# A change to a kernel

A Trainium2 kernel in raw Bass. Each change is traced through the code before it is run; then its result is given, and at the end why.

## The inputs

From the reference program:

~~~python
D_MODEL = 1024
BATCH = 1
SEQ = 512
DEPTH = 1
GRID_W = 64
CTX_LEN = 256
MIX_WIDTH = D_MODEL
RWKV_WIDTH = MIX_WIDTH // 2
HEAD_SIZE = 64
RWKV_HEADS = RWKV_WIDTH // HEAD_SIZE
FNET_WIDTH = MIX_WIDTH - RWKV_WIDTH
FNET_GROUPS = 8
FNET_GROUP_W = FNET_WIDTH // FNET_GROUPS
DECAY_LORA = 64
ICLR_LORA = 64
GATE_LORA = 128
N_DIR = 2
SHIFT_WIDTH = 3 * RWKV_WIDTH + N_DIR * (DECAY_LORA + ICLR_LORA + GATE_LORA)
IN_WIDTH = SHIFT_WIDTH + FNET_WIDTH
N_EXPERTS = 32
TOP_K = 4
D_FF = D_MODEL
SWIGLU_LIMIT = 7.0
SWIGLU_ALPHA = 1.702
EXPERT_BLOCK = 128
DEEPNORM_ALPHA = (2.0 * DEPTH) ** 0.25
DEEPNORM_BETA = (8.0 * DEPTH) ** -0.25
LN_EPS = 1e-5
GN_EPS = 64e-5
DEPTH_2 = 2
HEAD_DIM = 64
Q_BLOCK = 128
ROPE_THETA = 10000.0
EPS = 1e-6
NSA_HEADS = 8
NSA_KV_GROUPS = 2
NSA_CMP_LEN = 32
NSA_CMP_STRIDE = 16
NSA_CMP_HIDDEN = 128
NSA_SEL_LEN = 64
NSA_SEL_TOPK = 16
NSA_WINDOW = 512
FORCE_SCORE = 1e9
NSA_WIDTH = NSA_HEADS * HEAD_DIM
NSA_KV_WIDTH = NSA_KV_GROUPS * HEAD_DIM
def setup_inputs(seed=0):
    out = dict(first_inputs(seed))
    for name, value in second_inputs(seed + 1).items():
        if name != "x":
            out[name + "_2"] = value
    return out
def setup_inputs(seed=0):
    import zlib
    import numpy as np
    out = dict(_drawn_inputs(seed))
    spreads = {}
    factors = {'c_ctx': 2.88,
     'b_ada': 3.591,
     'w2_decay': 8.0,
     'a0': 3.39,
     'a2_iclr': 3.948,
     'r_k': 7.457,
     'k_k': 5.135,
     'k_a': 5.708,
     'gn_g': 8.0,
     'gn_b': 8.0,
     'b_fno': 8.0,
     'b_router': 8.0,
     'b1': 8.0,
     'b2': 8.0,
     'norm_g_2': 3.075,
     'mem_norm_g_2': 8.0,
     'nsa_q_norm_2': 8.0,
     'nsa_k_norm_2': 8.0,
     'cmp_pe_k_2': 8.0,
     'cmp_pe_v_2': 4.24,
     'fox_q_norm_2': 8.0,
     'fox_k_norm_2': 8.0,
     'mem_q_norm_2': 8.0,
     'mem_k_norm_2': 8.0}
    for name, (base, spread) in spreads.items():
        noise = np.random.default_rng([zlib.crc32(name.encode()), seed]).standard_normal(out[name].shape)
        drawn = base * np.exp(spread * noise) if base else spread * noise
        out[name] = __import__('jax').numpy.asarray(drawn.astype(out[name].dtype))
    for name, factor in factors.items():
        out[name] = (out[name] * factor).astype(out[name].dtype)
    return out
~~~

## The kernel

This version passes the check below. Parts that the changes do not touch are left out, as marked.

~~~python
from contextlib import ExitStack, contextmanager
import numpy as np
import concourse.bass as bass
from concourse import mybir
F32 = mybir.dt.float32
F32R = mybir.dt.float32r
I32 = mybir.dt.int32
U32 = mybir.dt.uint32
ALU = mybir.AluOpType
ACT = mybir.ActivationFunctionType
AX_X = mybir.AxisListType.X
P = 128
# ... lines 13 to 16 left out
TT = SEQ // P
ALLT = SEQ + CTX
TA = ALLT // P
# ... lines 20 to 22 left out
HS = 64
# ... lines 24 to 44 left out
NCMP = 31
# ... lines 46 to 50 left out
def constants():
# ... lines 52 to 85 left out
    ok = (n[None, :] < NCMP) & (n[None, :] * 16 + 31 <= t[:, None])
    def rows(a):
# ... lines 88 to 90 left out
    half = 32
# ... lines 92 to 141 left out
def bc(ap, axis, n):
    ap = ap.unsqueeze(axis)
    shape = list(ap.shape)
    shape[axis] = n
    return ap.to_broadcast(shape)
# ... lines 147 to 174 left out
def front(nc, A, ps, T, Q, ring, first_weights, H, spill):
    S = T["s"]
    nq = 4
    ada_names = [f"ada_in{i}" for i in range(len(ring))]
    with stage(nc, *ada_names, "lat_in", "ctx_in", "tab_in", "col_in", "ln_in", "c_in", "w_first", "sig_ready", "wide_ready", "prod", "part_out",
# ... lines 180 to 189 left out
        groups = [(t, h) for t in range(TA) for h in range(2)]
# ... lines 191 to 211 left out
        def _(act):
# ... lines 213 to 222 left out
            for v, ts in enumerate((slice(0, TT), slice(TT, TA))):
                act.wait_ge(var_ready, v + 1)
                act.activation(mv[:, ts, 1], mv[:, ts, 1], ACT.Sqrt).then_inc(root_ready, 1)
# ... lines 226 to 230 left out
            def part_kept(n):
                act.wait_ge(prod, n + 1)
                if n >= 2:
                    act.wait_ge(cols, n - 1)
# ... lines 235 to 243 left out
            act.wait_ge(turned_out, len(groups))
# ... lines 245 to 257 left out
        def _(dve):
# ... lines 259 to 268 left out
            def rows_scaled(v):
# ... lines 270 to 272 left out
                for t in parts[v]:
                    dve.tensor_scalar(x[:, t, :], x[:, t, :], mv[:, t, 0:1], mv[:, t, 1:2], ALU.subtract, ALU.mult).then_inc(scaled, 1)
# ... lines 275 to 279 left out
            dve.tensor_reduce(Q["sel"][:, :], S("ident").rearrange("p (j q) -> p q j", q=32)[:, 0:2, :], AX_X, ALU.add).then_inc(sel_ready, 1)
# ... lines 281 to 288 left out
            dve.wait_ge(cols, nq)
# ... lines 290 to 295 left out
            dve.wait_ge(turned_out, len(groups))
            for i, (v, k) in enumerate(jobs):
# ... lines 298 to 300 left out
                dve.tensor_tensor(result(v, k, "lo"), h, result(v, k, "hi").bitcast(F32), ALU.subtract).then_inc(lo_done, 1)
# ... lines 302 to 305 left out
        def _(pe):
# ... lines 307 to 321 left out
            def columns(n):
# ... lines 323 to 326 left out
                last.then_inc(cols, 1)
# ... lines 328 to 356 left out
def project_in(nc, A, bank, T, H, ring, whi, wlo, F, rows_out, cleared):
# ... lines 358 to 360 left out
    with stage(nc, *names, "mu_in", "mu_ready", "lat", "ctx", "padded", "kept", "dve_step", "padded_used", "shift_done", "squashed", "w_hi", "w_lo",
# ... lines 362 to 445 left out
        def _(dve):
# ... lines 447 to 449 left out
            def lower_weights(j):
                dve.wait_ge(w_hi, j + 1)
                dve.tensor_tensor(wlo[j // 2 % nb][:, :, (j % 2) * P:(j % 2) * P + P], piece(j), whi[j % 2].bitcast(F32), ALU.subtract).then_inc(w_lo, 1)
# ... lines 453 to 481 left out
def load_head(sp, A, rows, weights, l, c, memt, landed):
    sp.dma_start(rows[:, :, :], memt[l]).then_inc(landed, 16)
# ... lines 484 to 494 left out
def rwkv_prepare(nc, A, ps, T, W, c, memt, kvrows, kv1_in):
    S = T["s"]
# ... lines 497 to 500 left out
    with stage(nc, "low", "sig", "sq_in", "sumsq", "capped", "root", "inverse", "spread", "exp_in", "exps", "rk_ready", "rk_sum",
# ... lines 502 to 504 left out
        groups = [(lambda t: v[:, t * P:(t + 1) * P], W["vrow"][:, ts, :], ts) for ts in parts]
# ... lines 506 to 520 left out
        def _(pe):
# ... lines 522 to 527 left out
            def turn_rows(g):
                src, _, ts = groups[g]
# ... lines 530 to 572 left out
        def _(act):
            def rows_out(g):
                _, dst, ts = groups[g]
                act.wait_ge(turned, g + 1)
                act.activation(dst, ps[:, T_BANKS[g % 4], 0:(ts.stop - ts.start) * P].rearrange("p (a b) -> p a b", b=P), ACT.Copy).then_inc(turned_out, 1)
# ... lines 578 to 590 left out
            for d in range(2):
# ... lines 592 to 594 left out
                act.activation(W["lw"][:, d, :], W["ci"][:, d, :], ACT.Exp, scale=-DECAY).then_inc(act_step, 1)
                act.wait_ge(act_step, d + 1)
                act.activation(W["ci"][:, d, :], W["ci"][:, d, :], ACT.Exp, scale=DECAY).then_inc(exps, 1)
# ... lines 598 to 605 left out
            act.wait_ge(turned_out, len(groups))
        @block.vector
        def _(dve):
            done = Chain(dve, dve_step)
            done(dve.tensor_scalar(W["kk"][:, :], k, par[:, 6:7], None, ALU.mult))
            for d in range(2):
# ... lines 612 to 616 left out
                if d == 0:
                    dve.tensor_tensor(W["e1"][:, d, :], ci, lw, ALU.subtract).then_inc(exp_in, 1)
# ... lines 619 to 626 left out
            dve.reciprocal(W["inv"][:, :], W["inv"][:, :]).then_inc(inverse, 1)
# ... lines 628 to 648 left out
def rwkv_chunks(nc, ps, T, W):
    S = T["s"]
# ... lines 651 to 672 left out
    with stage(nc, "eyes", "scores", "masked", "near", "started", "y_prod", "y_out", "x_prod", "x_out", "t_prod", "t_out", "akv", "akv_out",
# ... lines 674 to 683 left out
        def _(pe):
            def tokens(tt, c2):
                return slice(tt * P + CH * c2, tt * P + CH * c2 + CH)
            def score(g):
                for d in range(2):
# ... lines 689 to 696 left out
                    mm.then_inc(scores, 1)
            def score_context(g):
# ... lines 699 to 707 left out
                mm.then_inc(scores, 1)
# ... lines 709 to 857 left out
        def _(dve):
            done = Chain(dve, dve_step)
            def begin(g):
                if g < LAT:
                    for d in range(2):
                        dve.wait_ge(scores, 2 * g + d + 1)
# ... lines 864 to 868 left out
                else:
                    dve.wait_ge(scores, 2 * LAT + 1)
# ... lines 871 to 916 left out
def load_modulation(sp, A, W, c, ada_in):
    w = A["w_ada"][0].rearrange("(k p) n -> p k n", p=P)
    for q in range(2):
        at = (4 + 2 * c + q) * 512
        for half in range(2):
            sp.dma_start(W["ada"][2 * q + half], w[:, 4 * half:4 * half + 4, at:at + 512]).then_inc(ada_in, 16)
    at = (4 + 2 * c) * 512
    sp.dma_start(W["adab"][:, :], A["b_ada"][:, at:at + 1024]).then_inc(ada_in, 16)
def rwkv_scan(nc, A, ps, T, W, c, memt, kv0_in, ada_in):
# ... lines 926 to 929 left out
    with stage(nc, "zeroed", "moved0", "moved1", "state0", "state1", "seen", "added", "based") as (
# ... lines 931 to 937 left out
        def _(pool):
# ... lines 939 to 944 left out
            rows = W["base"][:, :].rearrange("p (g s) -> p g s", s=P)
            pool.tensor_tensor(rows, rows, bc(T["gnb"][:, c * P:(c + 1) * P], 1, 8), ALU.add).then_inc(based, 1)
# ... lines 947 to 983 left out
    S = T["s"]
# ... lines 985 to 1058 left out
def fourier(nc, A, ps, T, B, Y, memt):
    F = T["b"]
    halves = SEQ // 2
    with stage(nc, "folded", "folded_out", "chan", "chan_out", "pos", "pos_out", "mem_in", "mg_in", "mt", "mt_out", "mean_in", "root", "memt_kept",
# ... lines 1063 to 1098 left out
        def _(pe):
# ... lines 1100 to 1103 left out
            for i in range(2 * TT):
# ... lines 1105 to 1109 left out
                for j in range(4):
                    rows = T["fT"][:, j, :].rearrange("p (h q r) -> p r h q", h=2, r=2)[:, tt // 2, tt % 2, :]
# ... lines 1112 to 1147 left out
def mix_out(nc, A, ps, T, spill, H, K, N, kvrows, mods, mods_kept):
    S = T["s"]
    with stage(nc, "w_in0", "w_in1", "w_in2", "w_in3", "x_in", "gate_in", "mod_in", "row_hi", "row_lo", "hi_done", "lo_done", "prod", "dve_step", "pool_step",
# ... lines 1151 to 1156 left out
        def _(sp):
# ... lines 1158 to 1168 left out
            sp.dma_start(N["shift"][:, :], mods[0, D:2 * D].partition_broadcast(P)).then_inc(mod_in, 16)
# ... lines 1170 to 1174 left out
            done(pool.tensor_tensor(N["both"][:, :], N["bias"][:, :], N["scale"][:, :], ALU.mult))
            done(pool.tensor_tensor(N["shift"][:, :], N["shift"][:, :], N["both"][:, :], ALU.add))
# ... lines 1177 to 1203 left out
        def _(dve):
            done = Chain(dve, dve_step)
            for j in range(4):
                at = slice(2 * j, 2 * j + 2)
                dve.wait_ge(row_hi, j + 1)
                dve.tensor_tensor(H["lo"][:, at, :], T["mixT"][:, at, :], H["hi"][:, at, :].bitcast(F32), ALU.subtract).then_inc(row_lo, 1)
            for q in range(4):
                dve.wait_ge(hi_done, q + 1)
                dve.tensor_tensor(K["lo"][q][:, :, :], K["raw"][q][:, :, :], K["hi"][q][:, :, :].bitcast(F32), ALU.subtract).then_inc(lo_done, 1)
# ... lines 1213 to 1225 left out
            for n in range(2):
                cut = slice(n * 512, (n + 1) * 512)
# ... lines 1228 to 1232 left out
def settle(nc, A, ps, T, R, M, N, spill, rows_in, raw_in, stored, kmt):
    S = T["s"]
# ... lines 1235 to 1238 left out
    with stage(nc, "b_in", "var_ready", "root_ready", "scaled", "normed", "taken", "h_ready", "kept", "saved", "turned", "ht_out", "high", "pool_step",
# ... lines 1240 to 1258 left out
        def _(pool):
# ... lines 1260 to 1268 left out
            for i in (1, 3):
                lo = slice(E * i, E * i + E)
                done(pool.tensor_tensor(M["b12"][lo, :], N["b1r"][lo, :], M["b12"][lo, :].bitcast(F32), ALU.subtract))
        @block.tensor
        def _(pe):
            def turn_rows(t):
# ... lines 1275 to 1277 left out
                for k in range(KD):
                    mm = pe.transpose(ps[:, 2 * (t % 2) + k // 4, (k % 4) * P:(k % 4) * P + P], h[:, t, k * P:(k + 1) * P], S("ident"))
# ... lines 1280 to 1286 left out
            for i in range(2 * LAYERS):
                for j in range(2):
                    for m in range(2):
                        at = (2 * (i % 2) + j) * P
                        mm = pe.transpose(ps[:, 4 + i, (2 * j + m) * P:(2 * j + m + 1) * P], N["kvr"][:, 2 * (i // 2) + m, at:at + P], S("ident"))
# ... lines 1292 to 1313 left out
            for tt in range(TT):
                last = pe.transpose(ps[0:E, 6, tt * P:(tt + 1) * P], R["gates"][:, tt, :], S("ident"))
            last.then_inc(gt_turned, 1)
            pe.wait_ge(listed, 1)
            for j in range(JK):
                for lanes in (slice(0, 64), slice(64, P)):
# ... lines 1320 to 1322 left out
        def _(act):
# ... lines 1324 to 1344 left out
            act.activation(T["g4"][:, :, :], T["g4"][:, :, :], ACT.Exp).then_inc(e4, 1)
# ... lines 1346 to 1350 left out
        def _(dve):
# ... lines 1352 to 1356 left out
            done(dve.reciprocal(mv[:, :, 1], mv[:, :, 1]))
            dve.scalar_tensor_tensor(out=N["minus"][:, :], in0=mv[:, :, 0], scalar=-1.0, in1=mv[:, :, 1], op0=ALU.mult, op1=ALU.mult).then_inc(scaled, 1)
            for t in range(TT):
# ... lines 1360 to 1362 left out
                dve.tensor_tensor(h[:, t, :], h[:, t, :], N["shift"][:, :], ALU.add).then_inc(h_ready, 1)
# ... lines 1364 to 1368 left out
            dve.tensor_tensor(T["g4"][:, :, :], R["m8"][:, :, 0:TOPK], bc(R["m8"][:, :, 0], 2, TOPK), ALU.subtract).then_inc(top, 1)
# ... lines 1370 to 1380 left out
            dve.tensor_reduce(R["sel"][:, :, :], by_expert, AX_X, ALU.add).then_inc(sel, 1)
            dve.wait_ge(e4, 1)
            done(dve.tensor_reduce(R["sum4"][:, :], T["g4"][:, :, :], AX_X, ALU.add))
            done(dve.reciprocal(R["sum4"][:, :], R["sum4"][:, :]))
# ... lines 1385 to 1387 left out
            dve.tensor_reduce(R["gates"][:, :, :], part_by, AX_X, ALU.add).then_inc(gated, 1)
# ... lines 1389 to 1393 left out
            done(dve.tensor_reduce(R["nblk"][:, :], R["over"][:, :, :], AX_X, ALU.add))
# ... lines 1395 to 1399 left out
            done(dve.tensor_reduce(key, pairs, AX_X, ALU.add))
            done(dve.tensor_tensor(place, bc(S("turn"), 2, E), bc(key, 1, E), ALU.is_equal))
            done(dve.tensor_tensor(pairs, place, bc(R["nblk"][:, :], 1, E), ALU.mult))
            done(dve.tensor_reduce(R["nblk"][:, :], pairs, AX_X, ALU.add))
            done(dve.tensor_tensor_scan(key, S("ones")[:, 0:E], R["nblk"][:, :], 0.0, ALU.mult, ALU.add))
            done(dve.tensor_tensor(key, key, R["nblk"][:, :], ALU.subtract))
            done(dve.tensor_tensor(pairs, place.rearrange("p j e -> p e j"), bc(key, 1, E), ALU.mult))
            done(dve.tensor_reduce(R["first"][:, :], pairs, AX_X, ALU.add))
            def chosen(dst, per_token_expert):
                done(dve.tensor_tensor(part, eq, per_token_expert, ALU.mult))
                done(dve.tensor_reduce(dst, R["part"][:, :, :], AX_X, ALU.add))
# ... lines 1411 to 1415 left out
            done(dve.tensor_reduce(R["low"][:, :], R["over"][:, 0:JK, :], AX_X, ALU.add))
# ... lines 1417 to 1424 left out
            done(dve.tensor_reduce(key, pairs, AX_X, ALU.add))
# ... lines 1426 to 1434 left out
def experts(nc, A, ps, T, R, M, raw_in, stored, cleared, gathered, rows_in, rows_out):
    S = T["s"]
# ... lines 1437 to 1441 left out
    with stage(nc, "used", "indexed", "picked", "bias_done", "turned", "x_out", "biased", "mixed", "sig", "acted", "at", "at_out",
# ... lines 1443 to 1502 left out
        def _(pe):
# ... lines 1504 to 1508 left out
            def turn_rows(w):
                pe.wait_ge(gathered, w * 16 + 16)
                for k in range(KD // 2):
                    for half, rows in enumerate((slice(0, HT), slice(HT, P))):
                        o, x, eye = ps[:, TURNED + half, k * HT:(k + 1) * HT], M["xrow"][rows, k * P:(k + 1) * P], S("ident")[rows, rows]
                        mm = pe.transpose(o, x, eye) if k + half else pe.matmul(o, x, eye, start=True, stop=True)
# ... lines 1515 to 1520 left out
            def expert(i, j):
                e = i * EU + j
                with pe.Fori(0, blocks_of(pe, e)) as _:
                    w = now()
                    def piece(s):
                        slot, turn_no = (NP * j + s) % NS, (NP * j + s) // NS
                        pe.wait_ge(raw_in[slot], i * (16 * EU * NP // NS) + (16 * turn_no + 16))
                        for k in range(2):
                            kk = 2 * (s % 4) + k
                            for h in range(2):
                                part = slice(HT * h, HT * h + HT)
# ... lines 1532 to 1537 left out
                    def turn_act(p):
                        pe.wait_ge(acted, 2 * w + p + 1)
                        for i2 in range(2):
                            o, x = ps[:, ROWS_T, (2 * p + i2) * P:(2 * p + i2 + 1) * P], M["arow"][:, p, i2 * P:(i2 + 1) * P]
                            if p:
                                mm = pe.transpose(o, x, S("ident"))
                                continue
                            for part in (slice(0, HT), slice(HT, P)):
                                mm = pe.matmul(o[part, :], x[:, part], S("ident"), start=True, stop=True)
# ... lines 1547 to 1633 left out
def combine(nc, A, ps, T, x, G, spill, rows, rows_out, mods):
    S = T["s"]
    with stage(nc, "x_in", "par_in", "b2_in", "weighed", "summed", "var_ready", "root_ready", "dve_step") as (
# ... lines 1637 to 1645 left out
        def _(pool):
            for j in range(TT * TOPK):
                pool.indirect_dma_start(G["row"][:, j, :], None, rows_out, bass.IndirectOffsetOnAxis(ap=T["slot"][:, j:j + 1], axis=0)).then_inc(rows[j // TOPK], 16)
        @block.tensor
        def _(pe):
            pe.wait_ge(b2_in, 16)
            for tt in range(TT):
                for half in range(2):
                    pe.matmul(ps[:, 2 * tt + half, :], T["gT"][:, tt * P:(tt + 1) * P], G["b2"][:, half * 512:(half + 1) * 512],
                              start=True, stop=False)
            pe.wait_ge(weighed, TT * TOPK)
            for tt in range(TT):
                pe.wait_ge(rows[tt], 16 * TOPK)
                for half in range(2):
                    for k in range(TOPK):
                        mm = pe.matmul(ps[:, 2 * tt + half, :], G["weight"][:, TOPK * tt + k, :],
                                       G["row"][:, TOPK * tt + k, half * 512:(half + 1) * 512], start=False, stop=(k == TOPK - 1))
# ... lines 1663 to 1671 left out
        def _(dve):
# ... lines 1673 to 1685 left out
            def norm(t):
                dve.wait_ge(root_ready, t + 1)
                done(dve.reciprocal(mv[:, t, 1:2], mv[:, t, 1:2]))
                done(dve.tensor_scalar(x[:, t, :], x[:, t, :], mv[:, t, 0:1], mv[:, t, 1:2], ALU.subtract, ALU.mult))
                done(dve.tensor_tensor(x[:, t, :], x[:, t, :], G["gain"][:, :], ALU.mult))
                done(dve.tensor_tensor(x[:, t, :], x[:, t, :], G["bias"][:, :], ALU.add))
            for j in range(TT * TOPK):
                dve.tensor_scalar(G["weight"][:, j, :], S("ident"), T["g4"][:, j // TOPK, j % TOPK:j % TOPK + 1], None, ALU.mult).then_inc(weighed, 1)
# ... lines 1694 to 1698 left out
def project_z(nc, A, l, ps, T, L, x, X, ss, Z, silu, sg, sq, r, hi_t, lo_t, raw, hi, lo):
    S = T["s"]
# ... lines 1701 to 1716 left out
    with stage(nc, *[f"raw_in{i}" for i in range(nr)], "hi_done", "lo_done", "used", "prod", "prod_out", "sig", "silu_out", "mean_in", "root", "dve_step",
# ... lines 1718 to 1738 left out
        def _(pe):
            for t in range(TT):
                pe.wait_ge(h_ready, t + 1)
                for k in range(KD):
                    last = pe.transpose(ps[:, 2 * t + k // 4, (k % 4) * P:(k % 4) * P + P], X["h"][:, t, k * P:(k + 1) * P], S("ident"))
# ... lines 1744 to 1781 left out
        def _(act):
            def high(q):
# ... lines 1784 to 1792 left out
                cut = (slice(None), slice(None), slice(0, width[q // parts]))
# ... lines 1794 to 1826 left out
        def _(dve):
            done = Chain(dve, dve_step)
            def squares(j):
# ... lines 1830 to 1832 left out
                s4 = sq[:, 0:t * h * size].rearrange("p (t h s) -> p t h s", t=t, h=h)
                done(dve.tensor_tensor(s4, v, v, ALU.mult))
                done(dve.tensor_reduce(r[:, 0:t * h].rearrange("p (t h) -> p t h", t=t), s4, AX_X, ALU.add))
                dve.tensor_scalar(r[:, 0:t * h], r[:, 0:t * h], 1.0 / size, RMS_EPS, ALU.mult, ALU.add).then_inc(mean_in, 1)
            def scaled(j):
# ... lines 1838 to 1840 left out
                done(dve.reciprocal(r[:, 0:t * h], r[:, 0:t * h]))
# ... lines 1842 to 1845 left out
            def rope(v):
# ... lines 1847 to 1858 left out
                dve.tensor_tensor(x1, x1, t2, ALU.subtract)
                done(dve.tensor_tensor(x2, x2, t1, ALU.add))
            def low(q):
# ... lines 1862 to 1864 left out
                if q // parts in (0, nrow):
                    for k in range(step):
                        r4, h4, l4 = by_pair(q, k)
                        last = dve.tensor_tensor(l4, r4, h4.bitcast(F32), ALU.subtract)
                    last.then_inc(lo_done, 1)
                    return
                cut = (slice(None), slice(None), slice(0, width[q // parts]))
                dve.tensor_tensor(lo[q % nh][cut], raw[q % nr][cut], hi[q % nh][cut].bitcast(F32), ALU.subtract).then_inc(lo_done, 1)
# ... lines 1873 to 1875 left out
            def low_rows(t):
                dve.wait_ge(row_hi, t + 1)
                at = slice(t * P, (t + 1) * P)
                dve.tensor_tensor(lo_t[:, :, at], turned_tile(t), hi_t[:, :, at].bitcast(F32), ALU.subtract).then_inc(row_lo, 1)
# ... lines 1880 to 1882 left out
            done(dve.reciprocal(ss[:, 0:TT], ss[:, 0:TT]))
# ... lines 1884 to 1910 left out
def compressed(nc, ps, T, L, Z, r, loads):
    S = T["s"]
    s4 = Z["cp"][:, :, :].rearrange("p t (h n) -> p t h n", n=32)
    s3 = Z["cp"][:, :, :].rearrange("p t (h n) -> p (t h) n", n=32)
    groups = [slice(g * HS, (g + 1) * HS) for g in range(2)]
    with stage(nc, "pe_t", "pe_out", "blk", "hid", "sg", "silu", "hid_t", "hid_out", "two", "two_out", "k_mean", "k_root", "k_normed", "kc_t", "kc_out",
               "scores", "shifted", "expd", "probs", "pt", "pt_out", "dve_step", "loaded") as (
            block, pe_t, pe_out, blk, hid, sg, silu, hid_t, hid_out, two, two_out, k_mean, k_root, k_normed, kc_t, kc_out,
            scores, shifted, expd, probs, pt, pt_out, dve_step, loaded):
# ... lines 1920 to 1926 left out
        def _(pe):
            for i in range(2):
                last = pe.transpose(ps[:, 0, i * 32:(i + 1) * 32], L["pe"][:, i, :, :].rearrange("p g d -> p (g d)"), S("ident")[0:32, 0:32])
            last.then_inc(pe_t, 1)
            for l in range(32):
                pe.wait_ge(blk, 2 + 2 * (l // 16))
                for i in range(2):
                    for g, rows in enumerate(groups):
                        at = 32 * (2 * i + g)
                        last = pe.matmul(ps[at:at + 32, 1, 0:P], Z["blk"][rows, i, l, :], L["cw1"](i, l)[rows, :], start=(l == 0), stop=(l == 31))
            last.then_inc(hid, 1)
            pe.wait_ge(silu, 1)
            pe.transpose(ps[:, 2, 0:P], Z["hrow"][:, :], S("ident")).then_inc(hid_t, 1)
            pe.wait_ge(hid_out, 1)
            for g, cols in enumerate(groups):
                pe.matmul(ps[0:32, 5, cols], Z["hid"][:, 0, g, :], L["cw2"][:, 0, :], start=True, stop=True)
                for o in range(4):
                    last = pe.matmul(ps[32 * o:32 * o + 32, 6, cols], Z["hid"][:, 1, g, :], L["cw2"][:, 1, :], start=True, stop=True)
            last.then_inc(two, 1)
            pe.wait_ge(k_normed, 1)
            pe.transpose(ps[:, 7, 0:32], Z["kcr"][:, :], S("ident")[0:32, 0:32]).then_inc(kc_t, 1)
# ... lines 1948 to 1963 stand in the diff
            act.activation(Z["peT"][:, :, :], ps[:, 0, 0:64].rearrange("p (i l) -> p i l", i=2), ACT.Copy).then_inc(pe_out, 1)
            act.wait_ge(hid, 1)
            act.activation(Z["hsg"][:, :], ps[:, 1, 0:P], ACT.Sigmoid).then_inc(sg, 1)
            act.wait_ge(two, 1)
            act.activation(Z["kcr"][:, :], ps[0:32, 5, 0:P], ACT.Copy).then_inc(two_out, 1)
            act.activation(Z["vc"][:, :], ps[:, 6, 0:P], ACT.Copy).then_inc(two_out, 1)
            act.wait_ge(k_mean, 1)
# ... lines 1971 to 1981 stand in the diff
            done(dve.memset(Z["blk"][:, :, :, NCMP:32], 0.0))
            dve.wait_ge(pe_out, 1)
            for half in range(2):
                for i, src in enumerate((Z["kcT"], Z["vcT"])):
                    v = src[:, :].rearrange("p (n s) -> p s n", s=16)
                    at = slice(16 * half, 16 * half + 16)
                    dve.tensor_tensor(Z["blk"][:, i, at, 0:NCMP], v[:, :, half:NCMP + half], bc(Z["peT"][:, i, at], 2, NCMP), ALU.add).then_inc(blk, 1)
            dve.wait_ge(sg, 1)
            dve.tensor_tensor(Z["hrow"][:, :], ps[:, 1, 0:P], Z["hsg"][:, :], ALU.mult).then_inc(silu, 1)
            dve.wait_ge(hid_t, 1)
            dve.tensor_copy(Z["hid"][:, :, :, :], ps[:, 2, 0:P].rearrange("p (i g n) -> p i g n", i=2, g=2)).then_inc(hid_out, 1)
            kc3 = Z["kcr"][:, :].rearrange("p (g s) -> p g s", s=HS)
            sq3 = Z["kcs"][:, :].rearrange("p (g s) -> p g s", s=HS)
            dve.wait_ge(two_out, 1)
            done(dve.tensor_tensor(sq3, kc3, kc3, ALU.mult))
            done(dve.tensor_reduce(r[0:32, 0:2], sq3, AX_X, ALU.add))
            dve.tensor_scalar(r[0:32, 0:2], r[0:32, 0:2], 1.0 / HS, RMS_EPS, ALU.mult, ALU.add).then_inc(k_mean, 1)
            dve.wait_ge(k_root, 1)
# ... lines 2000 to 2022 stand in the diff
    with stage(nc, "scores", "top", "expd", "normed", "pt", "pt_out", "pv", "o_out", "dve_step", "loaded") as (
            block, scores, top, expd, normed, pt, pt_out, pv, o_out, dve_step, loaded):
        @block.sync
        def _(sp):
            for dst, src in loads:
                sp.dma_start(dst, src).then_inc(loaded, 16)
            if loads:
                sp.wait_ge(loaded, 16 * len(loads))
        n = len(units)
        ends = {u["out"]: i for i, u in enumerate(units)}
        starts = {}
        for i, u in enumerate(units):
            starts.setdefault(u["out"], i)
        @block.tensor
        def _(pe):
            def score(i):
                u = units[i]
                banks = [ps[:, (i % 2) * 2 + x, :] for x in range(2)]
                if i >= 2:
                    pe.wait_ge(expd, 2 * (i - 1))
# ... lines 2043 to 2047 left out
                mm.then_inc(scores, 1)
            def turn_probs(i):
                pe.wait_ge(normed, i + 1)
                if i >= 1:
                    pe.wait_ge(pt_out, i)
                for x in range(2):
                    for b in range(units[i]["n"] // P):
                        mm = pe.transpose(ps[:, 4 + x, b * P:(b + 1) * P], Z["p"][:, i % NB, x, b * P:(b + 1) * P], S("ident"))
                mm.then_inc(pt, 1)
            def values(i):
# ... lines 2058 to 2064 left out
                pe.wait_ge(pt_out, i + 1)
# ... lines 2066 to 2081 left out
        def _(act):
            def exponentials(i):
                u = units[i]
                act.wait_ge(top, i + 1)
                if i >= NB:
                    act.wait_ge(pt, i - NB + 1)
                for x in range(2):
                    act.activation(Z["p"][:, i % NB, x, 0:u["n"]], ps[:, (i % 2) * 2 + x, 0:u["n"]], ACT.Exp, bias=Z["nm"][:, i % 4, x:x + 1],
                                   accum_out=Z["sum"][:, i % 4, x:x + 1]).then_inc(expd, 1)
            def turned_out(i):
                u = units[i]
                act.wait_ge(pt, i + 1)
                if i >= 2:
                    act.wait_ge(pv, i - 1)
                act.activation(Z["pT"][:, i % 2, :, 0:u["n"]], ps[:, 4:6, 0:u["n"]], ACT.Copy).then_inc(pt_out, 1)
# ... lines 2097 to 2101 left out
        @block.vector
        def _(dve):
            done = Chain(dve, dve_step)
            def maximum(i):
                u = units[i]
                dve.wait_ge(scores, i + 1)
                done(dve.tensor_reduce(Z["mx"][:, i % 4, :], ps[:, (i % 2) * 2:(i % 2) * 2 + 2, 0:u["n"]], AX_X, ALU.max))
                dve.tensor_scalar(Z["nm"][:, i % 4, :], Z["mx"][:, i % 4, :], -1.0, None, ALU.mult).then_inc(top, 1)
            def normalise(i):
                u = units[i]
                rs = Z["rs"][:, i % 4, :]
                dve.wait_ge(expd, 2 * i + 2)
                done(dve.reciprocal(rs, Z["sum"][:, i % 4, :]))
                if u["gate"] is not None:
                    done(dve.tensor_tensor(rs, rs, u["gate"], ALU.mult))
                for x in range(2):
                    p = Z["p"][:, i % NB, x, 0:u["n"]]
# ... lines 2119 to 2128 stand in the diff
                    o = outs[units[i]["out"]]
                    dve.tensor_tensor(o["to"], o["from"], o["silu"], ALU.mult).then_inc(o_out, 1)
def turn_and_forget(nc, ps, bank, T, Z, L, groups):
    S = T["s"]
    F_BANK = 4
    with stage(nc, "turned", "evac_v", "evac_a", "eased", "sq", "logf", "cum", "blank", "cum_out", "low_out", "dve_step") as (
            block, turned, evac_v, evac_a, eased, sq, logf, cum, blank, cum_out, low_out, dve_step):
        f = Z["zb"][:, :, 280:288]
        total = ps[0:8, F_BANK, :]
        rows = ((0, 0), (64, 0), (0, 1), (64, 1))
        def placed(g):
            dst = groups[g][1]
            src = bank[g % 4][0:dst.shape[0], 0:dst.size() // dst.shape[0]]
            return dst, src if dst.ndim == 2 else src.rearrange("p (a b) -> p a b", a=dst.shape[1])
        @block.tensor
        def _(pe):
            def turn_group(g):
                if g >= 4:
                    pe.wait_ge(evac_v if g % 2 == 0 else evac_a, (g - 4) // 2 + 1)
                for i, src in enumerate(groups[g][0]):
                    last = pe.transpose(bank[g % 4][:, i * P:(i + 1) * P], src, S("ident"))
# ... lines 2150 to 2158 left out
            for g in range(8, len(groups)):
                turn_group(g)
        @block.scalar
        def _(act):
# ... lines 2163 to 2167 left out
            act.activation(Z["lf"][:, 1, :, :], Z["lf"][:, 1, :, :], ACT.Exp).then_inc(sq, 1)
# ... lines 2169 to 2178 left out
            for at, sign in rows:
                act.activation(Z["cc"][at:at + 8, sign, :], total, ACT.Copy, scale=-1.0 if sign else 1.0).then_inc(cum_out, 1)
            for g in range(13, len(groups), 2):
# ... lines 2182 to 2184 left out
        def _(dve):
# ... lines 2186 to 2197 left out
            dve.tensor_tensor(Z["lf"][:, 0, :, :], Z["lf"][:, 0, :, :], Z["lf"][:, 1, :, :], ALU.subtract).then_inc(logf, 1)
# ... lines 2199 to 2205 left out
            for at, sign in rows:
                high = Z["cc"][0:8, sign, :].bitcast(F32)
                if sign == 0:
                    dve.tensor_tensor(Z["cc"][at + 32:at + 40, 0, :], total, high, ALU.subtract).then_inc(low_out, 1)
                else:
                    dve.scalar_tensor_tensor(out=Z["cc"][at + 32:at + 40, 1, :], in0=total, scalar=-1.0, in1=high,
                                             op0=ALU.mult, op1=ALU.subtract).then_inc(low_out, 1)
            for g in range(14, len(groups), 2):
                out(g)
            dve.wait_ge(low_out, 4)
def finish(nc, A, ps, T, U, l, x, oT, raw, hi, lo):
# ... lines 2217 to 2225 left out
    with stage(nc, *[f"raw_in{i}" for i in range(nr)], "hi_done", "lo_done", "used", "gates", "branch", "sg", "mul", "o_hi", "o_lo", "summed",
# ... lines 2227 to 2230 left out
        def _(sp):
            for q in range(ahead, every):
# ... lines 2233 to 2245 left out
                elif b == 0:
                    for g in range(2):
                        half = A[names[0]][l].rearrange("(g r d) n -> g d r n", g=2, r=4)[g][:, :, n * 512:(n + 1) * 512]
                        sp.dma_start(to[g * HS:(g + 1) * HS, :, :], half).then_inc(raw_in[q % nr], 16)
# ... lines 2250 to 2254 left out
        def _(pe):
# ... lines 2256 to 2259 left out
            def merged(q, tt):
# ... lines 2261 to 2270 left out
                for k in range(4):
                    kk, at = base + k, slice(tt * P, (tt + 1) * P)
# ... lines 2273 to 2279 left out
            def turn_columns(n):
                for k in range(4):
                    for tt in range(TT):
                        at = (4 * n + k) * P
                        mm = pe.transpose(ps[:, 4 * n + k, tt * P:(tt + 1) * P], U["u"][:, tt, at:at + P], T["s"]("ident"))
                    mm.then_inc(u_turned, 1)
            def out_piece(i):
# ... lines 2287 to 2289 left out
                for k, m in order:
                    kk, at = 4 * part + k, slice(m * P, (m + 1) * P)
# ... lines 2292 to 2351 left out
        def _(dve):
            done = Chain(dve, dve_step)
            def low(q):
# ... lines 2355 to 2357 left out
                dve.tensor_tensor(lo[q % nh], raw[q % nr], hi[q % nh].bitcast(F32), ALU.subtract).then_inc(lo_done, 1)
            def low_columns(n):
                for k in range(4 * n, 4 * n + 4):
                    dve.wait_ge(u_hi, k + 1)
                    dve.tensor_tensor(U["ol"][:, k, :], ps[:, k, :], U["oh"][:, k, :].bitcast(F32), ALU.subtract).then_inc(u_lo, 1)
# ... lines 2363 to 2388 left out
            for i, c in enumerate(ORDER):
                dve.wait_ge(o_hi, i + 1)
                dve.tensor_tensor(U["ol"][:, c:c + 2, :], oT[:, c:c + 2, :], U["oh"][:, c:c + 2, :].bitcast(F32), ALU.subtract).then_inc(o_lo, 1)
# ... lines 2392 to 2423 left out
def tiles4(dst, src, cols, nt):
    out = []
    for c in range(cols):
        for t0 in range(0, nt, 4):
            ts = range(t0, min(t0 + 4, nt))
            out.append(([src(t, c) for t in ts], dst[:, c, t0 * P:(t0 + len(ts)) * P]))
    return out
def program(nc, A, out):
# ... lines 2432 to 2438 left out
    with ExitStack() as top:
        def sb(ctx, name, shape, dt=F32):
            return ctx.enter_context(nc.sbuf_tensor(name, shape, dt))
        top.enter_context(nc.allow_non_contiguous_dma(reason="vectors of a few thousand elements, channel by partition"))
        psum = top.enter_context(nc.psum_tensor("ps", [P, 8, 512], F32))
        ps = psum[:, :, :]
        bank = [psum[:, i, :] for i in range(8)]
# ... lines 2446 to 2457 left out
        rows = [top.enter_context(nc.semaphore(f"rows_back{i}")) for i in range(TT)]
        T["onerow"] = sb(top, "onerow", [1, P])
        T["memrs"] = sb(top, "memrs", [P, 2])
        ident = T["s"]("ident")
        N = {"stats": sb(top, "stats1", [P, 96]), "minus": sb(top, "minus1", [P, TT])}
        at = RING_AT + (LATE_SLOTS + EARLY) * 8192
        for n, shape in {"kvr": [P, 2 * LAYERS, 512], "x1": [P, TT, D], "hT": [P, KD, SEQ], "gain": [P, D], "bias": [P, D], "scale": [P, D], "shift": [P, D]}.items():
# ... lines 2465 to 2569 left out
        with ExitStack() as route:
# ... lines 2571 to 2594 left out
            with ExitStack() as s:
                G = {n: sb(s, "c_" + n, shape) for n, shape in {"row": [P, TT * TOPK, D], "weight": [P, TT * TOPK, P], "gate": [P, D], "gain": [P, D], "bias": [P, D], "b2": [E, D],
                                                                "stats": [P, 96]}.items()}
                combine(nc, A, ps, T, x, G, spill, rows, rows_out, mods)
        T["mask"] = sb(top, "mask", [P, 2, P], F32R)
        T["headrow"] = sb(top, "headrow", [P, 8], F32R)
        with stage(nc, "copied") as (block, copied):
            @block.vector
            def _(dve):
                dve.tensor_copy(T["mask"][:, 0, :], ident).then_inc(copied, 1)
# ... lines 2605 to 2612 left out
        for sem in [gathered, kv0_in, kv1_in, ada_in, mods_kept, stored, cleared] + raw_in + rows:
            nc.gpsimd.sem_clear(sem)
        settle_stages(nc)
def layer(nc, A, ps, bank, T, x, l, sb, kvrows, kmt):
    S = T["s"]
    ident = S("ident")
    with ExitStack() as lay:
# ... lines 2620 to 2625 left out
        with ExitStack() as zs:
# ... lines 2627 to 2632 left out
            with ExitStack() as s:
                X = {n: sb(s, "in_" + n, shape) for n, shape in {"h": [P, TT, D], "ng": [P, D], "tmp": [P, D]}.items()}
# ... lines 2635 to 2638 left out
            for n in ("qT", "fqT", "fkT", "mqT"):
# ... lines 2640 to 2642 left out
            groups = []
            for n, a in (("fqT", 1024), ("fkT", 1536), ("mqT", 2048), ("qT", 0)):
                groups += tiles4(Z[n], lambda t, c, a=a: za[:, t, a + c * P:a + (c + 1) * P], 4, TT)
            for n, a in (("vcT", 512), ("kcT", 640), ("ksT", 768), ("kwT", 896)):
                groups.append(([za[:, t, a:a + P] for t in range(TT)], Z[n][:, :]))
# ... lines 2648 to 2674 left out
            with ExitStack() as fox:
                Z["lf"] = sb(fox, "lf", [P, 2, TT, 8])
                Z["cc"] = sb(fox, "cc", [P, 2, SEQ], F32R)
                turn_and_forget(nc, ps, bank, T, Z, L, groups)
                common(fox, "fox")
                units, outs = [], []
                for c in range(4):
                    outs.append(result(c, 4 + c))
                    for i in range(TT):
                        n = (i + 1) * P
                        unit = {"n": n, "gate": None, "out": c, "joint": None, "lanes": []}
                        for side in range(2):
                            at, h = slice(HS * side, HS * side + HS), 2 * c + side
# ... lines 2688 to 2696 left out
            with ExitStack() as nsa:
                Z["cpT"] = sb(nsa, "cpT", [P, 2, SEQ])
                Z["vc"] = sb(nsa, "vc", [P, P])
                with ExitStack() as s:
                    Z["blk"] = spare[:, 0:2048].rearrange("p (i l n) -> p i l n", i=2, l=32)
                    Z["cp"] = spare[:, 9216:10240].rearrange("p (t n) -> p t n", t=TT)
                    Z["hrow"], Z["hsg"] = spare[:, 2048:2048 + P], spare[:, 2048 + P:2048 + 2 * P]
                    for n, shape in {"hid": [P, 2, 2, 32], "peT": [P, 2, 32], "kcr": [32, P], "kcs": [32, P], "kc": [P, 32], "cm": [P, 1, 32]}.items():
# ... lines 2705 to 2709 left out
                for rr in range(4):
                    lanes = [slice(g * HS, (g + 1) * HS) for g in range(2)]
                    outs.append(result(rr, rr, [(ps[lanes[g], 6 + rr % 2, :], Z["vc"][32 * rr:32 * rr + 32, lanes[g]], Z["cpT"][32 * rr:32 * rr + 32, g, :])
                                                for g in range(2)]))
                    for i in range(TT):
                        for kT, va, b in ((Z["ksT"], 0, 1), (Z["kwT"], 128, 2)):
                            n = (i + 1) * P
                            units.append({
                                "n": n, "gate": gates[:, i, rr, b, :], "out": rr, "joint": None,
                                "lanes": [{"q": Z["qT"][at, rr, i * P:n], "k": kT[at, 0:n], "extra": [masked(i)],
                                           "v": [zb[:, kb, va + g * HS:va + (g + 1) * HS] for kb in range(i + 1)],
                                           "o": ps[at, 6 + rr % 2, i * P:n], "start": False, "stop": i == TT - 1 and b == 2}
# ... lines 2722 to 2763 left out
~~~

## The check

Each version is built for the chip and then run in the instruction-level simulator with its race detector on. The run must end, and the outputs must be finite and agree with the reference within bounds. A version can fail by a data race, a semaphore race, a deadlock, NaN or inf, wrong values, a read of memory that it has not written, or a refusal by the build. The simulator fills memory that was never written with NaN and refuses most reads of bytes that still belong to an earlier tile.

## Change 1, to the kernel above

~~~diff
--- before.py
+++ after.py
@@ -1948,16 +1948,19 @@
             pe.wait_ge(kc_out, 1)
             pe.wait_ge(two_out, 2)
             for tt in range(TT):
-                for h in range(8):
-                    g, rr = h // 4, h % 4
-                    last = pe.matmul(ps[:, 4 * g + tt, rr * 32:(rr + 1) * 32], Z["qT"][groups[g], rr, tt * P:(tt + 1) * P], Z["kc"][groups[g], :],
-                                     start=True, stop=True)
-            last.then_inc(scores, 1)
-            pe.wait_ge(probs, 1)
+                for rr in range(4):
+                    for g in range(2):
+                        last = pe.matmul(ps[:, 4 * g + tt, rr * 32:(rr + 1) * 32], Z["qT"][groups[g], rr, tt * P:(tt + 1) * P], Z["kc"][groups[g], :],
+                                         start=True, stop=True)
+                if tt % 2 == 1:
+                    last.then_inc(scores, 1)
             for tt in range(TT):
+                if tt % 2 == 0:
+                    pe.wait_ge(probs, tt // 2 + 1)
                 for g in range(2):
-                    last = pe.transpose(ps[:, 2 + g, tt * P:(tt + 1) * P], Z["cp"][:, tt, g * P:(g + 1) * P], S("ident"))
-            last.then_inc(pt, 1)
+                    last = pe.transpose(ps[:, 2 + g + tt // 2 * 2, tt * P:(tt + 1) * P], Z["cp"][:, tt, g * P:(g + 1) * P], S("ident"))
+                if tt % 2 == 1:
+                    last.then_inc(pt, 1)
         @block.scalar
         def _(act):
             act.wait_ge(pe_t, 1)
@@ -1971,11 +1974,15 @@
             act.activation(r[0:32, 0:2], r[0:32, 0:2], ACT.Sqrt).then_inc(k_root, 1)
             act.wait_ge(kc_t, 1)
             act.activation(Z["kc"][:, :], ps[:, 7, 0:32], ACT.Copy).then_inc(kc_out, 1)
-            act.wait_ge(shifted, 1)
-            act.activation(s3, s3, ACT.Exp).then_inc(expd, 1)
-            act.wait_ge(pt, 1)
-            act.activation(Z["cpT"][:, :, :], ps[:, 2:4, :], ACT.Copy).then_inc(pt_out, 1)
-            act.wait_ge(pt_out, 1)
+            for half in range(2):
+                rows = s3[:, 16 * half:16 * half + 16, :]
+                act.wait_ge(shifted, half + 1)
+                act.activation(rows, rows, ACT.Exp).then_inc(expd, 1)
+            for half in range(2):
+                cols = slice(256 * half, 256 * half + 256)
+                act.wait_ge(pt, half + 1)
+                act.activation(Z["cpT"][:, :, cols], ps[:, 2 + 2 * half:4 + 2 * half, cols], ACT.Copy).then_inc(pt_out, 1)
+            act.wait_ge(pt_out, 2)
         @block.vector
         def _(dve):
             done = Chain(dve, dve_step)
@@ -2000,23 +2007,33 @@
             done(dve.reciprocal(r[0:32, 0:2], r[0:32, 0:2]))
             done(dve.tensor_tensor(kc3, kc3, bc(r[0:32, 0:2], 2, HS), ALU.mult))
             dve.tensor_tensor(kc3, kc3, bc(L["kg"][0:32, 0, :], 1, 2), ALU.mult).then_inc(k_normed, 1)
-            dve.wait_ge(scores, 1)
             add = S("cmpadd").rearrange("p (t n) -> p t n", t=TT)
             ok = S("cmpok").rearrange("p (t n) -> p t n", t=TT)
-            for g in range(2):
-                done(dve.tensor_tensor(s4[:, :, 4 * g:4 * g + 4, :], ps[:, 4 * g:4 * g + 4, 0:P].rearrange("p t (r n) -> p t r n", r=4),
-                                       bc(add, 2, 4), ALU.add))
-            done(dve.tensor_reduce(Z["cm"][:, 0, :], s3, AX_X, ALU.max))
-            dve.tensor_tensor(s3, s3, bc(Z["cm"][:, 0, :], 2, 32), ALU.subtract).then_inc(shifted, 1)
-            dve.wait_ge(expd, 1)
-            done(dve.tensor_tensor(s4, s4, bc(ok, 2, 8), ALU.mult))
-            done(dve.tensor_reduce(Z["cm"][:, 0, :], s3, AX_X, ALU.add))
-            done(dve.tensor_scalar(Z["cm"][:, 0, :], Z["cm"][:, 0, :], 1e-30, None, ALU.max))
-            done(dve.reciprocal(Z["cm"][:, 0, :], Z["cm"][:, 0, :]))
             g0 = Z["gate"][:, :, :].rearrange("p t (h b) -> p t h b", b=3)[:, :, :, 0]
-            c3 = Z["cm"][:, 0, :].rearrange("p (t h) -> p t h", t=TT)
-            done(dve.tensor_tensor(c3, c3, g0, ALU.mult))
-            dve.tensor_tensor(s3, s3, bc(Z["cm"][:, 0, :], 2, 32), ALU.mult).then_inc(probs, 1)
+            def shift(half):
+                ts = slice(2 * half, 2 * half + 2)
+                rows, cm = s3[:, 16 * half:16 * half + 16, :], Z["cm"][:, 0, 16 * half:16 * half + 16]
+                dve.wait_ge(scores, half + 1)
+                for g in range(2):
+                    done(dve.tensor_tensor(s4[:, ts, 4 * g:4 * g + 4, :], ps[:, 4 * g + 2 * half:4 * g + 2 * half + 2, 0:P].rearrange("p t (r n) -> p t r n", r=4),
+                                           bc(add[:, ts, :], 2, 4), ALU.add))
+                done(dve.tensor_reduce(cm, rows, AX_X, ALU.max))
+                dve.tensor_tensor(rows, rows, bc(cm, 2, 32), ALU.subtract).then_inc(shifted, 1)
+            def weigh(half):
+                ts = slice(2 * half, 2 * half + 2)
+                rows, cm = s3[:, 16 * half:16 * half + 16, :], Z["cm"][:, 0, 16 * half:16 * half + 16]
+                dve.wait_ge(expd, half + 1)
+                done(dve.tensor_tensor(s4[:, ts, :, :], s4[:, ts, :, :], bc(ok[:, ts, :], 2, 8), ALU.mult))
+                done(dve.tensor_reduce(cm, rows, AX_X, ALU.add))
+                done(dve.tensor_scalar(cm, cm, 1e-30, None, ALU.max))
+                done(dve.reciprocal(cm, cm))
+                c3 = cm.rearrange("p (t h) -> p t h", t=2)
+                done(dve.tensor_tensor(c3, c3, g0[:, ts, :], ALU.mult))
+                dve.tensor_tensor(rows, rows, bc(cm, 2, 32), ALU.mult).then_inc(probs, 1)
+            shift(0)
+            shift(1)
+            weigh(0)
+            weigh(1)
 def attention(nc, ps, T, Z, units, outs, loads=()):
     S = T["s"]
     NB = 3
@@ -2119,10 +2136,10 @@
                     mm = dve.tensor_scalar(p, p, rs[:, x:x + 1], None, ALU.mult)
                 mm.then_inc(normed, 1)
             for t in range(n + 4):
+                if 0 <= t - 1 < n:
+                    normalise(t - 1)
                 if t < n:
                     maximum(t)
-                if 0 <= t - 1 < n:
-                    normalise(t - 1)
                 i = t - 4
                 if i >= 0 and ends[units[i]["out"]] == i:
                     dve.wait_ge(pv, i + 1)
~~~

### Trace

1. The hunks, in order.
- Hunk 1, PE in `compressed`: the score loop goes from `h` to `rr` outer, `g` inner; `scores` is raised after tt=1 and tt=3; the transposes wait on `probs` 1 and 2, write bank `2 + g + tt // 2 * 2`, and raise `pt` twice.
- Hunk 2, ACT: Exp in two halves of `s3` (`shifted`, `expd`); the `cpT` copy in two halves from banks 2:4 and 4:6 (`pt`, `pt_out`, final wait 2).
- Hunk 3, DVE: `shift(half)` and `weigh(half)` over halves of `s3`, `s4`, `cm`, `add`, `ok`, `g0`; order shift 0, shift 1, weigh 0, weigh 1.
- Hunk 4, DVE in `attention`: `normalise(t - 1)` moves ahead of `maximum(t)`.

2. Score matmul banks. TT = 512/128 = 4. The output is `ps[:, 4 * g + tt, rr * 32:(rr + 1) * 32]`. tt=0 gives banks 0 and 4, tt=1 banks 1 and 5, tt=2 banks 2 and 6, tt=3 banks 3 and 7. The set of (tt, rr, g) triples is unchanged. The operands use `groups[g]`, rows 0:64 or 64:128, so two row tiles now alternate matmul by matmul. The Trainium skill, "PSUM — Partial Sum Buffer", states that different row tiles writing one bank and quadrant collide. Do they share a bank? g=0 writes only banks 0 to 3 and g=1 only banks 4 to 7. Each bank sees a single row tile. Every matmul has `start=True, stop=True`, which clears bits and leaves the neighbouring columns' data in place.

3. `scores` as a completion signal. The increment sits on the last matmul of tt=1 (rr=3, g=1) and of tt=3. The Trainium skill, "TensorE: Matmul & The Clock Gate", states that matmuls start and end in program order, also across tiles. So `scores`=1 covers banks 0, 1, 4, 5 and `scores`=2 covers banks 2, 3, 6, 7.

4. `shift(0)` beside the running PE. It reads `ps[:, 4 * g + 2 * half:4 * g + 2 * half + 2, 0:P]`: banks 0:2 and 4:6. PE meanwhile writes banks 2, 6, 3, 7. The two sets are disjoint. ACT's last PSUM reads (banks 5, 6, 7) finished before `two_out`=2 and `kc_out`=1, which PE awaits before any score. `shift(1)` reads banks 2:4 and 6:8 after `dve.wait_ge(scores, 2)`.

5. Slices. `cp` is [P, 4, 256], so h=8 and `s3` is [P, 32, 32] with index 8t+h. Rows 0:16 are t=0,1 and rows 16:32 are t=2,3, matching `ts`. `cm` columns 0:16 and 16:32 match, and `c3` with `t=2` is [P, 2, 8], as is `g0[:, ts, :]`. The PSUM view is [P, 2, 4, 32], as are `s4[:, ts, 4g:4g+4, :]` and `bc(add[:, ts, :], 2, 4)`. Each add has one PSUM input. Every `s3` half is written by both `g` trips before its reduce.

6. Transposes over banks that `shift(1)` reads. tt=0,1 write banks 2 and 3, columns 0:128 and 128:256, after `pe.wait_ge(probs, 1)`. Could this overtake the DVE read of banks 2:4? That read is wrapped in `done(...)` in `shift(1)`, and `probs`=1 comes from the last instruction of `weigh(0)`, later on DVE. The definition of `Chain` is left out; its use with `dve_step` is that of increment then wait. tt=2,3 write banks 4 and 5, columns 256:384 and 384:512, after `probs`=2; those banks were read under `done` in `shift(0)`. Both overwrites follow their reads.

7. ACT copies. half=0 reads banks 2:4, columns 0:256, after `pt`=1, raised by the last transpose of tt=1. PE may then be writing banks 4 and 5, not 2 or 3; DVE in `weigh(1)` touches SBUF only. half=1 reads banks 4:6, columns 256:512, after `pt`=2; g=0 lies in bank 4 and g=1 in bank 5, landing in `cpT[:, g, 256:512]`. All 512 columns of both groups are written, and `act.wait_ge(pt_out, 2)` equals the two increments.

8. Unchained neighbours on DVE. The subtract ending `shift(0)` has no `done`; it writes rows 0:16 and reads `cm` 0:16. `shift(1)` touches rows 16:32 and `cm` 16:32 only. `weigh(0)` rewrites rows 0:16 and `cm` 0:16 behind `dve.wait_ge(expd, 1)`, which follows ACT's wait on `shifted`=1, the subtract's completion. `weigh(1)` stands behind `expd`=2 and so `shifted`=2. The final multiply of `weigh(0)` reads `cm` 0:16 and writes rows 0:16, apart from everything in `weigh(1)`. ACT's Exp of half 0 runs beside `shift(1)` on other rows. PE reads `cp[:, 0:2]` while DVE writes `cp[:, 2:4]`.

9. Semaphores in `compressed`. `scores`, `shifted`, `expd`, `probs`, `pt`, `pt_out` each get two increments from one engine, in order, and waits 1 then 2, except `pt_out`, which has the one wait for 2. The chain runs scores 1, shifted 1, expd 1, scores 2, shifted 2, probs 1, expd 2, probs 2. ACT does both Exps before waiting on `pt`, and PE issues all scores before waiting on `probs`. No wait points backwards.

10. Attention order. DVE now runs maximum(0), normalise(0), maximum(1), normalise(1), and at t=n normalise(n-1) alone. `normalise(t-1)` needs `expd` ≥ 2t, which needs `top` ≥ t from maximum(t-1), already issued in trip t-1. Formerly maximum(t) came first. Does anything that feeds exponentials(t-1) need `top` = t+1? `exponentials(i)` waits `top` ≥ i+1 and `pt` ≥ i-2 only; `turn_probs(i-3)` needs `normed` ≥ i-2, given long before. ACT may place `turned_out(j)` ahead of exponentials(t-1); that needs `pt` ≥ j+1, so normalise(j). The loops that order PE and ACT work are left out. In the old order normalise(t-1) also had to finish before normalise of any later unit, and whatever stands ahead of exponentials(t-1) on ACT or PE can depend on maximum(t) only through exponentials(t), which comes later on ACT. Normalise itself moves earlier, so waits on `normed` are met no later in DVE order. No new cycle appears.

11. Attention data order. Score banks `(i % 2) * 2 + x`: maximum(t) reads them after `scores` ≥ t+1, and ACT reads them after `top` ≥ t+1. ACT's exponentials(t-1) uses the other pair. `score(i)` waits `expd` ≥ 2(i-1), which follows maximum(i-2) through `top`. The unchained multiplies ending normalise(t-1) read `rs` and write `p`; maximum(t) writes `mx` and `nm` slot t%4. `nm` slot t%4 was last read by exponentials(t-4), finished before the wait `expd` ≥ 2t. `mx` slot t%4 was read by the `top` instruction of t-4, also covered by that wait. `p` slot i%3 keeps `act.wait_ge(pt, i - NB + 1)`.

12. Weighing. No fault was found in the printed lines. The riskiest new access is the transpose into banks 2 and 3 while the second half is still in work; `pe.wait_ge(probs, tt // 2 + 1)` closes it, since `shift(1)` precedes `weigh(0)` with its reads chained. The second transposes avoid ACT's copy by moving to banks 4 and 5. The forecast is a pass, with the unseen attention loops as the remaining risk.

Verdict before the run: it passes the check (chance of passing: 90 in 100).

### Result

The version passed the check.

## Why change 1 passed

A near version failed with a data race:

~~~text
PsumBankConflict: PSUM bank conflict (core 0): PE WRITE(ps) and the earlier Activation READ(ps) both use PSUM bank 2, partitions 0-31, and nothing orders them: the earlier instruction is Activation instruction #1019 and engine PE is only synchronized with Activation instructions through #1018.
Prior Instruction I-16637 : ACT Activation wait:S[pt_1]>=1 out=[dt.float32@cpT_set:[[1024, 128], [512, 2], [1, 256]]] in=[dt.float32@ps_set+1024:[[4096, 128], [512, 2], [1, 256]], 0, 1, 0] func=ActivationFunctionType.Copy  update:S[pt_out_1]++1
[cut]
~~~

From that version to this one:

~~~diff
--- before.py
+++ after.py
@@ -1959,5 +1959,5 @@
                     pe.wait_ge(probs, tt // 2 + 1)
                 for g in range(2):
-                    last = pe.transpose(ps[:, 2 + g, tt * P:(tt + 1) * P], Z["cp"][:, tt, g * P:(g + 1) * P], S("ident"))
+                    last = pe.transpose(ps[:, 2 + g + tt // 2 * 2, tt * P:(tt + 1) * P], Z["cp"][:, tt, g * P:(g + 1) * P], S("ident"))
                 if tt % 2 == 1:
                     last.then_inc(pt, 1)
@@ -1982,5 +1982,5 @@
                 cols = slice(256 * half, 256 * half + 256)
                 act.wait_ge(pt, half + 1)
-                act.activation(Z["cpT"][:, :, cols], ps[:, 2:4, cols], ACT.Copy).then_inc(pt_out, 1)
+                act.activation(Z["cpT"][:, :, cols], ps[:, 2 + 2 * half:4 + 2 * half, cols], ACT.Copy).then_inc(pt_out, 1)
             act.wait_ge(pt_out, 2)
         @block.vector
~~~

The split into halves lets PE and ACT work on PSUM at the same time, and that overlap is where the change could most easily break. The Trainium skill, "PSUM — Partial Sum Buffer", states that two engines on one bank and quadrant collide even at disjoint columns.

In the near version the tt=2,3 transposes wrote `ps[:, 2 + g, tt * P:(tt + 1) * P]`, columns 256:512 of banks 2 and 3, behind `probs` = 2 only. `probs` = 2 follows `expd` = 2, the second Exp, and nothing later on ACT. The next ACT instruction is the half-0 copy, which the message prints with `wait:S[pt_1]>=1`, offset `ps_set+1024` (bank 2), two banks, 256 columns. This fits "#1019" with PE "only synchronized ... through #1018". The PE write is cut from the message; the only PE writes to bank 2 that follow `pt` = 1 in this stage are the g=0 transposes of tt=2 and tt=3.

This version holds through `2 + g + tt // 2 * 2`: tt=2,3 go to banks 4 and 5, and `ps[:, 2 + 2 * half:4 + 2 * half, cols]` reads them after `pt` = 2. Banks 4 and 5 were last read under `done` in `shift(0)`, ahead of `probs`. The original had one copy after the single `pt`, so it had no overlap. No run on a chip is shown.

The trace in hindsight. Step 7 decided it: during the half-0 copy PE writes "banks 4 and 5, not 2 or 3". Step 12 ranked the overwrite of banks 2 and 3 after `shift(1)` as the riskiest access and gave the move to banks 4 and 5 second place; the near version's conflict lay in the second. Step 6 rested on the left-out `Chain`, and step 10 on the left-out PE and ACT loops of `attention`. The pass settles both for the simulator only: no race and no deadlock there.

To carry over. When a PE write and its PSUM evacuation are split into halves that overlap, list the banks each half writes and reads. Disjoint columns of one bank and quadrant still collide, so the later half needs other banks or quadrants, or a wait that covers the earlier copy.
